# A change to a kernel

A Trainium2 kernel in raw Bass. Each change is traced through the code before it is run; then its result is given, and at the end why.

## The inputs

From the reference program:

~~~python
D_MODEL = 1024
BATCH = 1
SEQ = 512
DEPTH = 1
DEC_BATCH = 8
DEC_SEQ = 1
PAST_LEN = 4096
PAGE_SIZE = 128
MIX_WIDTH = D_MODEL
GM_WIDTH = MIX_WIDTH // 2
CV_WIDTH = MIX_WIDTH - GM_WIDTH
GM_HEADS = 4
GM_HEAD_DIM = GM_WIDTH // GM_HEADS
CHUNK = 128
CV_GROUPS = 4
CONV_WIDTH = 31
IN_COLS = 2 * GM_WIDTH + 2 * CV_WIDTH
N_MEM = 256
XA_HEADS = 4
XA_HEAD_DIM = D_MODEL // XA_HEADS
N_GROUPS = 4
EXPERTS_PER_GROUP = 8
TOP_K_IN_GROUP = 2
EXPERT_FF = D_MODEL // 4
EPS = 1e-6
kernel_name = "hymba_gmlp_conformer_memxattn_hmoe_step"
~~~

The reference program's inputs, by name, type and shape:

~~~text
x_prompt: float32 [1, 512, 1024]
x_sample: float32 [8, 1, 1024]
mem_prompt: float32 [1, 256, 1024]
cache_conv: float32 [1, 8, 30, 512]
cache_mem_k: float32 [1, 8, 256, 4, 256]
cache_mem_v: float32 [1, 8, 256, 4, 256]
norm_mix_g: float32 [1, 1024]
w_in: float32 [1, 1024, 2048]
gm_ln_g: float32 [1, 4, 128]
gm_ln_b: float32 [1, 4, 128]
gm_ws: float32 [1, 4, 128, 128]
gm_bs: float32 [1, 4, 128]
conv_w: float32 [1, 31, 512]
conv_b: float32 [1, 512]
cv_ln_g: float32 [1, 512]
cv_ln_b: float32 [1, 512]
w_out: float32 [1, 1024, 1024]
norm_mem_g: float32 [1, 1024]
norm_xa_g: float32 [1, 1024]
xa_wq: float32 [1, 1024, 1024]
xa_wk: float32 [1, 1024, 1024]
xa_wv: float32 [1, 1024, 1024]
xa_wo: float32 [1, 1024, 1024]
norm_ffn_g: float32 [1, 1024]
router_g: float32 [1, 1024, 4]
router_g_b: float32 [1, 4]
router_e: float32 [1, 1024, 4, 8]
router_e_b: float32 [1, 4, 8]
exp_w1: float32 [1, 4, 8, 1024, 256]
exp_w3: float32 [1, 4, 8, 1024, 256]
exp_w2: float32 [1, 4, 8, 256, 1024]
final_norm_g: float32 [1024]
~~~

## The kernel

This version passes the check below. Parts that the changes do not touch are left out, as marked.

~~~python
from contextlib import ExitStack
import numpy as np
import concourse.bass as bass
from concourse import mybir
F32 = mybir.dt.float32
F32R = mybir.dt.float32r
I32 = mybir.dt.int32
ALU = mybir.AluOpType
ACT = mybir.ActivationFunctionType
AX_X = mybir.AxisListType.X
P = 128
D = 1024
KT_D = D // P
SEQ = 512
NS = 8
T = SEQ + NS
HT = T // 2
TILES = [(0, P), (P, P), (2 * P, P), (3 * P, P), (SEQ, NS)]
NT = len(TILES)
GM = 512
HEADS = 4
TAPS = 31
# ... lines 23 to 27 left out
NG, NE = 4, 8
EXPERTS = NG * NE
# ... lines 30 to 32 left out
SLOT_BYTES = 4 * CHUNK
RAW = 4
BAND = 32
# ... lines 36 to 58 left out
CAPS = [P // len(r) for r in ALL_ROUNDS for _ in r]
# ... lines 60 to 66 left out
def runs_of(values):
    out, at = [], 0
    while at < len(values):
        n, step = 1, values[at + 1] - values[at] if at + 1 < len(values) else 0
        while at + n < len(values) and values[at + n] == values[at + n - 1] + step:
            n += 1
        out.append((at, n, values[at], step))
        at += n
# ... lines 75 to 80 stand in the diff
          + [("wq", 0), ("kc", 0), ("wq", 1), ("kc", 1), ("wq", 2), ("wq", 3), ("wo", 0), ("kc", 2), ("wo", 1), ("kc", 3),
             ("kc", 4), ("vc", 3), ("kc", 5), ("kc", 6), ("vc", 0), ("vc", 1), ("vc", 2), ("kc", 7), ("vc", 4), ("vc", 5),
             ("vc", 6), ("vc", 7), ("wo", 2), ("wo", 3)])
SLOTS = 8
HOMES = {("wq", 0): 0, ("wq", 1): 1, ("wq", 2): 0, ("wq", 3): 1, ("wo", 0): 0, ("wo", 1): 1, ("wo", 2): 4, ("wo", 3): 5}
HOMES.update({("kc", i): 3 - i % 2 for i in range(8)})
# ... lines 87 to 93 left out
MM_ORDER = ([("w_in", i) for i in range(16)] + [("conv", 0), ("conv", 1)] + [("wk", i) for i in range(8)] + [("wv", i) for i in range(8)]
            + [("w_out", i) for i in range(8)]
            + [("wq", 0), ("wq", 1), ("wq", 2), ("score", 0), ("wq", 3), ("wq", 4), ("score", 1), ("wq", 5), ("wq", 6), ("score", 2),
               ("wq", 7), ("score", 3)]
            + [("pv", i) for i in range(4)] + [("wo",) + u for u in WO_UNITS])
MM_AT = {key: m for m, key in enumerate(MM_ORDER)}
TV_ORDER = ([f"x{j}" for j in range(NT - 1)] + ["cols_a", "cols_b", f"x{NT - 1}"] + ["rs0", "rs1", "ws", "cc0", "cc1"]
            + [f"v{j}" for j in range(NT)] + [f"mem{i}" for i in range(4)] + ["cs", "vs"] + [f"mix{h}" for h in range(4)]
            + ["lm0", "lm1", "kt0", "lv0", "lv1", "kt1", "kt2", "kt3"] + ["rs2", "rs3"]
# ... lines 103 to 109 stand in the diff
N_ROWS_A = 44
N_ROWS_B = TAPS * 4
def mm_after(n):
    kind, i = WEIGHTS[n]
    return MM_AT[("wo", 2 * i + 1, 1) if kind == "wo" else (kind, 2 * i + 1)] + 1
def trunk_kernel(nc, a, outs):
    (y_prompt, y_sample, conv_prompt, conv_sample, gmv_prompt, gmv_sample, mem_k_out, mem_v_out) = outs
    x_rows = nc.dram_tensor("x_rows", (T, D), F32, kind="Internal").ap()
    q_rows = nc.dram_tensor("q_rows", (HEADS, NS, XH_DIM), F32, kind="Internal").ap()
    y_rows = nc.dram_tensor("y_rows", (2 * T, D), F32, kind="Internal").ap()
    with ExitStack() as ctx:
        def sem(name):
            return ctx.enter_context(nc.semaphore(name))
# ... lines 123 to 129 left out
        def at(name, shape, dt, offset):
            return nc.alloc_sbuf_tensor_at(name, shape, dt, offset=offset)
# ... lines 132 to 134 left out
        extra_at = room(SLOT_BYTES)
# ... lines 136 to 139 left out
        ROW = 4 * T
        xh_at, xl_at, x_at, ch_at, cl_at = (room(8 * ROW) for _ in range(5))
        xT = at("xT", [P, 8, T], F32, x_at)
# ... lines 143 to 155 left out
        ident = sb("ident", [P, P])
        ones = sb("ones", [P, P])
# ... lines 158 to 169 left out
        s_at = room(2048 + 4 * 4 * NS * TAPS)
# ... lines 171 to 192 left out
        more = sb("more", [P, 1], I32)
# ... lines 194 to 197 left out
        cs = sb("cs", [P, 4, NS])
        fin_ss = sb("fin_ss", [P, NT])
        cHf = at("cHf", [P, 8, T], F32, ch_at)
        cLf = at("cLf", [P, 8, T], F32, cl_at)
        dw = [at(f"dw{i}", [P, 2, PE_TAPS, BAND], F32, o) for i, o in enumerate((extra_at, v_at))]
        conv_sq = at("conv_sq", [P, 4, T], F32, ch_at + 4 * ROW)
# ... lines 204 to 210 left out
        v_tok = at("v_tok", [P, 4, GM], F32, ch_at + 4 * ROW)
        u_act = cLf[:, 0:4, :]
        conv = cLf[:, 4:8, :]
        qT = cHf
        probs = [at(f"probs{i}", [P, 4, MEM], F32, glu_at + 4096 * i) for i in range(2)]
        qb = [at(f"qb{i}", [P, NS, XH_DIM], F32, o) for i, o in enumerate((extra_at, g1_at))]
        raw += [at(f"raw{RAW + i}", [P, CHUNK], F32, o) for i, o in enumerate((ch_at, ch_at + SLOT_BYTES, kT_at, extra_at))]
        pT = at("pT", [P, HEADS, 2, SEQ], F32, cl_at)
        q_s = at("q_s", [NS, D], F32, z_at)
        o_s = [at(f"o_s{g}", [P, D], F32, cl_at + 4096 * g) for g in range(2)]
# ... lines 221 to 227 stand in the diff
        fin_g = at("fin_g", [P, D], F32, xh_at + 4 * NT * D)
        r_at = [glu_at]
        def route(name, shape, dt=F32):
            o = r_at[0]
            r_at[0] += (4 * int(np.prod(shape[1:])) + 31) // 32 * 32
            assert r_at[0] <= rstd_at
            return at(name, shape, dt, o)
        r_bias = route("r_bias", [P, NG + EXPERTS])
        logits = route("logits", [P, NT, NG + EXPERTS])
# ... lines 237 to 239 left out
        g_ex = route("g_ex", [P, NT, NG])
        g_sum = route("g_sum", [P, NT])
        g_sel = route("g_sel", [P, NT, NG])
        e_all = route("e_all", [P, NT, NG, NE])
# ... lines 244 to 249 left out
        both = route("both", [P, NT, EXPERTS])
# ... lines 251 to 281 left out
        through = route("through", [P, EXPERTS])
# ... lines 283 to 324 left out
        mm_used = sem("mm_used")
        tv_ready = sem("tv_ready")
        tv_used = sem("tv_used")
        ta_ready = sem("ta_ready")
        ta_used = sem("ta_used")
# ... lines 330 to 340 left out
        diag_ready = sem("diag_ready")
        rs_ready = sem("rs_ready")
        z_act = sem("z_act")
        glu_ready = sem("glu_ready")
        dw_ready = sem("dw_ready")
        part_done = sem("part_done")
# ... lines 347 to 352 stand in the diff
        v_norm = sem("v_norm")
        v_ready = sem("v_ready")
        v_scaled = sem("v_scaled")
        a_ready = sem("a_ready")
        ttr_done = sem("ttr_done")
# ... lines 358 to 399 left out
        w13_in = [[sem(f"w13_in{i}_{h}") for i in range(RING)] for h in range(2)]
# ... lines 401 to 440 left out
        SOURCE = {"w_in": w2d["w_in"], "wk": w2d["xa_wk"], "wv": w2d["xa_wv"], "w_out": w2d["w_out"],
# ... lines 442 to 445 left out
        def values_done(eng, i):
            eng.wait_ge(tv_ready, TV_AT[f"or{i // 4}{i % 4 // 2}"] + 1)
        block = ctx.enter_context(nc.Block())
        @block.sync
        def _(sp):
            def load(c):
                kind, i = STREAM[c]
                slot = raw[HOME[c]]
                if BEFORE[c] is None:
                    if HOME[c] in (4, 5, 6):
                        sp.wait_ge(mm_ready, MM_AT[("score", 3)] + 1)
                    if HOME[c] == 7:
                        sp.wait_ge(kc_done, 6)
                else:
                    was, wi = STREAM[BEFORE[c]]
                    if was == "x":
                        sp.wait_ge(tv_ready, TV_AT[f"x{2 * wi + 1}"] + 1)
                        sp.wait_ge(ta_ready, TA_AT[f"x{2 * wi + 1}"] + 1)
# ... lines 464 to 466 left out
                    elif was == "mem":
                        sp.wait_ge(tv_ready, TV_AT["mem3"] + 1)
# ... lines 469 to 488 left out
                if kind == "w_out":
                    sp.dma_start(dst[:, 0:4, :], src[:, 0:4, :]).then_inc(landed[HOME[c]], 16)
                    for g in range(4):
                        rows = SOURCE[kind][GM + g * P:GM + (g + 1) * P, col:col + 256].rearrange("(r q) n -> q r n", q=BAND)
                        sp.dma_start(dst[g * BAND:(g + 1) * BAND, 4:8, :], rows).then_inc(landed[HOME[c]], 16)
# ... lines 494 to 498 left out
            for c in range(len(STREAM)):
# ... lines 500 to 510 left out
                if c == 16:
                    sp.wait_ge(ta_used, TA_AT["tail"] + 1)
# ... lines 513 to 518 left out
                if 17 <= c < 21:
                    h = c - 17
                    sp.wait_ge(mm_used, MM_AT[("wk", 2 * h + 1)] + 1)
                    sp.dma_start(mem_k_out[0, 0, :, h, :].rearrange("(t p) d -> p t d", p=P),
                                 zt[h % 2][:, 0:2 * XH_DIM].rearrange("p (t d) -> p t d", t=2)).then_inc(k_stored[h % 2], 16)
                if c == 24:
                    sp.wait_ge(mm_used, MM_AT[("wv", 7)] + 1)
# ... lines 526 to 548 left out
            sp.wait_ge(l_ready, W_AT[("wo", 3)] + 1)
            sp.wait_ge(tv_ready, TV_AT["so"] + 1)
            load_gate_up(2, 2)
            load_down(2, 2)
            sp.wait_ge(mm_ready, MM_AT[("wo", 5, 1)] + 1)
# ... lines 554 to 597 left out
            sp.dma_start(x2[0:NS, 4, :], x_rows[SEQ:T]).then_inc(x_back, 16)
# ... lines 599 to 601 left out
            rows = y_rows.rearrange("(t k) d -> t k d", k=2)
            for t, (t0, n) in enumerate(TILES):
                sp.dma_start(yr[t][0:n], rows[t0:t0 + n]).then_inc(yr_in[t], 16)
# ... lines 605 to 616 left out
        def _(act):
# ... lines 618 to 629 left out
            def take(name):
                assert TA_ORDER[ta_n[0]] == name
                ta_n[0] += 1
                act.wait_ge(ta_ready, ta_n[0])
                return ta[(ta_n[0] - 1) % 2]
            def split_h(n):
# ... lines 636 to 638 left out
                act.activation(w_h[n % 2][:], slot[:], ACT.Copy).then_inc(h_ready, 1)
            def square(k, n0):
                if n0 + k >= 2:
                    act.wait_ge(sq_added, n0 + k - 1)
                act.activation(zt[k % 2][:], xT[:, k, :], ACT.Square).then_inc(sq_ready, 1)
            def root(n):
                act.wait_ge(tv_used, TV_AT[("lv1", "rs3")[n]] + 1)
                act.activation(rstd[:], rstd[:], ACT.Sqrt).then_inc(rs_root, 1)
            for j, (t0, n) in enumerate(TILES):
                src = take(f"x{j}")
                act.activation(xT[:, 4:8, t0:t0 + n], src.rearrange("p (k t) -> p k t", k=4)[:, :, 0:n],
                               ACT.Copy).then_inc(ta_used, 1)
# ... lines 651 to 655 left out
            act.wait_ge(tv_used, TV_AT[f"x{NT - 1}"] + 1)
            act.wait_ge(ta_used, NT)
# ... lines 658 to 663 left out
            for n in range(8):
                if n >= 1:
                    split_h(n + 1)
                for m in (2 * n, 2 * n + 1):
                    if m in (2, 3, 6, 7):
                        g = {2: 0, 3: 1, 6: 2, 7: 3}[m]
                        act.wait_ge(mm_used, MM_AT[("w_in", m)] + 1)
                        act.activation(zt[g % 2][:], zt[g % 2][:], ACT.Sigmoid).then_inc(z_act, 1)
                    if m >= 8:
                        i = m - 8
                        act.wait_ge(mm_used, MM_AT[("w_in", m)] + 1)
                        dst = v_raw[:, i, :] if i < 4 else u_act[:, i - 4, :]
                        act.activation(dst, zt[i % 2][:], ACT.Gelu_apprx_tanh).then_inc(z_act, 1)
                    if m == 11:
                        src = take("tail")
                        act.activation(tail[:], src[0:PAST + NS, 0:GM], ACT.Copy).then_inc(ta_used, 1)
            act.wait_ge(v_mean, 1)
            act.activation(mv[:, :, :, 1], mv[:, :, :, 1], ACT.Sqrt).then_inc(v_root, 1)
            for i in range(4):
                act.wait_ge(tv_ready, TV_AT[f"mem{i}"] + 1)
# ... lines 684 to 698 left out
            for r in range(4):
                act.wait_ge(mm_ready, MM_AT[("conv", r // 2)] + 1)
                ins = act.activation(conv[:, r, 0:SEQ], mm[MM_AT[("conv", r // 2)] % 2][:, r % 2, :], ACT.Identity,
                                     bias=column("conv_b", r))
                ins.then_inc(conv_out, 1)
                if r % 2:
                    act.wait_ge(conv_out, r + 1)
                    act.sem_inc(mm_used, 1)
            act.wait_ge(m_mean, 2)
            for n in range(8, 16):
                split_h(n + 1)
                if n == 9:
                    for h in range(4):
                        act.wait_ge(a_ready, h + 1)
                        act.activation(cH[:, h, :], cLf[:, h, :], ACT.Copy).then_inc(xh_ready, 1)
                    act.wait_ge(tv_used, TV_AT["lm1"] + 1)
                    act.wait_ge(gmv_stored, 32)
                    act.activation(conv_sq[:], conv[:], ACT.Square).then_inc(sq_made, 1)
                if n == 10:
                    root(0)
                if n == 11:
                    act.wait_ge(conv_norm, 1)
                    for r in range(4):
                        act.activation(conv[:, r, :], conv[:, r, :], ACT.Silu, scale=column("cv_g", r),
                                       bias=column("cv_b", r)).then_inc(conv_out, 1)
                    for r in range(4):
                        act.wait_ge(conv_out, 4 + r + 1)
                        act.activation(cH[:, 4 + r, :], conv[:, r, :], ACT.Copy).then_inc(xh_ready, 1)
                for t in range(2):
# ... lines 728 to 730 left out
                    act.wait_ge(mm_ready, MM_AT[key] + 1)
                    if n < 12:
                        if h >= 2 and t == 0:
                            act.wait_ge(k_stored[h % 2], 16)
                            act.wait_ge(tv_ready, TV_AT[f"kt{h - 2}"] + 1)
# ... lines 736 to 738 left out
                    act.activation(dst, mm[MM_AT[key] % 2][:, 0, 0:MEM], ACT.Copy, scale=m_ss[:, t:t + 1]).then_inc(mm_used, 1)
            act.dma_start(router[:, :, 0:NG], a["router_g"][0].rearrange("(k p) g -> p k g", p=P)).then_inc(r_w_in, 16)
            act.dma_start(router[:, :, NG:], a["router_e"][0].rearrange("(k p) g e -> p k (g e)", p=P)).then_inc(r_w_in, 16)
            for n in range(16, 20):
                split_h(n + 1)
                for k in (2 * (n - 16), 2 * (n - 16) + 1):
                    act.wait_ge(mm_used, MM_AT[("w_out", k)] + 1)
# ... lines 746 to 753 left out
            def query_rows_out(h):
                src = take(f"qs{h}")
                act.activation(q_s[:, h * XH_DIM:(h + 1) * XH_DIM], src[0:NS, 0:XH_DIM], ACT.Copy).then_inc(ta_used, 1)
            def exps(h):
                act.wait_ge(p_max, h + 1)
                if h >= 2:
                    act.wait_ge(ta_ready, TA_AT[f"pt{h - 2}1"] + 1)
# ... lines 761 to 764 left out
                last.then_inc(mm_used, 1)
# ... lines 766 to 770 left out
            def probs_turned(h):
                for t in range(2):
                    src = take(f"pt{h}{t}")
                    act.activation(pT[:, h, t, :], src, ACT.Copy).then_inc(ta_used, 1)
            def values_out(h):
                m = MM_AT[("pv", h)]
                act.wait_ge(mm_ready, m + 1)
                act.activation(xH[:, 2 * h:2 * h + 2, 0:SEQ], mm[m % 2][:], ACT.Copy).then_inc(oh_ready, 1)
# ... lines 779 to 806 left out
            act.wait_ge(tv_ready, TV_AT["so"] + 1)
            act.dma_start(gk[:], a["norm_ffn_g"][0].rearrange("(p k) -> p k", k=KT_D)).then_inc(gk_in, 16)
            act.dma_start(r_bias[:, 0:NG], a["router_g_b"][0:1, :].broadcast_to([P, NG])).then_inc(r_in, 16)
            act.dma_start(r_bias[:, NG:], a["router_e_b"][0:1].rearrange("o g e -> o (g e)").broadcast_to(
                [P, EXPERTS])).then_inc(r_in, 16)
            act.activation(xH[:, :, SEQ:T], tv[TV_AT["so"] % 2][:, 0:8 * NS].rearrange("p (k s) -> p k s", k=8),
                           ACT.Copy).then_inc(oh_ready, 1)
            for k in range(8):
                if k in (2, 4):
# ... lines 816 to 824 stand in the diff
                for b in range(2):
                    src = take(f"t{j}{b}")
                    act.activation(x2[0:n, j, 512 * b:512 * b + 512], src[0:n, :], ACT.Copy).then_inc(ta_used, 1)
                act.wait_ge(ta_used, TA_AT[f"t{j}1"] + 1)
                act.dma_start(x_rows[t0:t0 + n, :], x2[0:n, j, :]).then_inc(x_stored, 16)
            act.wait_ge(g_dif, 1)
# ... lines 831 to 833 left out
            def columns_left(q, j, old=True):
# ... lines 835 to 837 left out
                for k in range(4):
                    last = act.activation(xeT[j][:, k, :], tv[0][:, k * P:(k + 1) * P], ACT.Copy, scale=gk[:, k:k + 1])
# ... lines 840 to 845 left out
            def y_left(q, j, scattered):
# ... lines 847 to 849 left out
                act.activation(ye[j][:, 0:512], mm[1][:, 0, :], ACT.Copy).then_inc(ya_ready, 1)
# ... lines 851 to 876 left out
        def _(dve):
            own_n = [0]
            def link(ins):
                own_n[0] += 1
                ins.then_inc(own, 1)
                dve.wait_ge(own, own_n[0])
            tv_n = [0]
            def take(name):
                assert TV_ORDER[tv_n[0]] == name, (name, TV_ORDER[tv_n[0]])
                tv_n[0] += 1
                dve.wait_ge(tv_ready, tv_n[0])
                return tv[(tv_n[0] - 1) % 2]
# ... lines 889 to 898 left out
            def mean(n):
                for b in range(2):
                    src = take((f"lv{b}", f"rs{2 + b}")[n])
                    dve.tensor_scalar(rstd[:, b, :], src[:, 0:HT], 1.0 / (GM, D)[n], EPS, ALU.mult, ALU.add).then_inc(tv_used, 1)
# ... lines 903 to 907 left out
            dve.memset(ones[:], 1.0).then_inc(dve_made, 1)
# ... lines 909 to 934 left out
            dve.wait_ge(tv_used, TV_AT[f"x{NT - 1}"] + 1)
            dve.wait_ge(ta_used, NT)
# ... lines 937 to 946 left out
            for j, (_, n) in enumerate(TILES):
                dve.tensor_scalar(diag[0:n, j, 0:n], ident[0:n, 0:n], tok_ss[0:n, j:j + 1], None, ALU.mult).then_inc(diag_ready, 1)
            for k in range(5, 8):
                moving_l(k, k + 1, "mix_g")
            for b in range(2):
                src = take(f"rs{b}")
                dve.tensor_copy(rstd[:, b, :], src[:, 0:HT]).then_inc(tv_used, 1)
            split_l(1)
            dve.wait_ge(tv_used, TV_AT["rs1"] + 1)
# ... lines 956 to 962 left out
            def samples_conv(i):
# ... lines 964 to 967 left out
                dve.tensor_reduce(cs[:, i, :], conv_s[:, i], AX_X, ALU.add).then_inc(convs_done, 1)
# ... lines 969 to 983 left out
            def gate(g):
                dve.wait_ge(z_act, g + 1)
                dve.wait_ge(mm_used, MM_AT[("w_in", LINEAR[g])] + 1)
# ... lines 987 to 990 left out
            for n in range(8):
                if n >= 1:
                    split_l(n + 1)
                for m in (2 * n, 2 * n + 1):
# ... lines 995 to 1006 left out
                    dve.tensor_tensor(dst.rearrange("p (b t) -> p b t", b=2), src, rstd[:], ALU.mult).then_inc(mm_used, 1)
# ... lines 1008 to 1021 left out
                    if m >= 12:
                        for j in ((0, 1), (2, 3), (4,), ())[m - 12]:
                            t0, n_t = TILES[j]
# ... lines 1025 to 1029 left out
                            dve.wait_ge(tv_used, TV_AT[f"v{j}"] + 1)
# ... lines 1031 to 1057 left out
            def keys_in(h):
                src = take(f"kt{h}")
# ... lines 1060 to 1062 left out
            def gated_mix(h):
                src = take(f"mix{h}")
# ... lines 1065 to 1068 left out
                dve.wait_ge(tv_used, TV_AT[f"mix{h}"] + 1)
                dve.wait_ge(z_act, 8 + h + 1)
                link(dve.tensor_tensor(u_act[:, h, 0:SEQ], u_act[:, h, 0:SEQ], tmp, ALU.mult))
                dve.tensor_tensor(u_act[:, h, SEQ:T], u_act[:, h, SEQ:T], vsT[:, h, :], ALU.mult).then_inc(a_ready, 1)
            def over_rows(x):
                return x.rearrange("p (o t) -> p o t", o=1).broadcast_to([P, 4, HT])
            src = take("cs")[:, 0:4 * NS].rearrange("p (r s) -> p r s", r=4)
# ... lines 1076 to 1081 stand in the diff
                if n == 8:
                    src = take("vs")
                    for h in range(HEADS):
                        last = dve.tensor_scalar(vsT[:, h, :], src[:, h * NS:(h + 1) * NS], ws00[:, h:h + 1],
                                                 bs_all[:, h, 0:1], ALU.mult, ALU.add)
                    last.then_inc(tv_used, 1)
                    dve.wait_ge(tv_used, TV_AT["vs"] + 1)
                    for h in range(HEADS):
                        gated_mix(h)
                    for b in range(2):
                        src = take(f"lm{b}")
                        part = conv[:, :, b * HT:(b + 1) * HT]
                        dve.scalar_tensor_tensor(part, over_rows(src[:, 0:HT]), -1.0 / GM, part, ALU.mult, ALU.add).then_inc(tv_used, 1)
                if n == 9:
# ... lines 1096 to 1101 stand in the diff
                    mean(0)
                    whole = rstd[:].rearrange("p b t -> p (b t)").rearrange("p (o t) -> p o t", o=1).broadcast_to([P, 4, T])
                    dve.tensor_tensor(conv[:], conv[:], whole, ALU.mult).then_inc(conv_norm, 1)
                if n == 12:
                    for i in range(4):
                        dve.wait_ge(xh_ready, 20 + i + 1)
                        dve.tensor_tensor(cL[:, 4 + i, :], conv[:, i, :], cH[:, 4 + i, :].bitcast(F32), ALU.subtract).then_inc(xl_ready, 1)
            dve.wait_ge(mm_used, MM_AT[("w_out", 0)])
            for n in range(16, 20):
                split_l(n + 1)
                for k in (2 * (n - 16), 2 * (n - 16) + 1):
                    src = mm_take(("w_out", k))[:, :, 0:HT]
                    xk = xT[:, k, :].rearrange("p (b t) -> p b t", b=2)
                    dve.tensor_tensor(xk, src, xk, ALU.add).then_inc(mm_used, 1)
# ... lines 1116 to 1120 left out
            def router_scaled():
# ... lines 1122 to 1124 left out
                dve.tensor_tensor(router[:], router[:], fg, ALU.mult).then_inc(rg_ready, 1)
            def queries(k):
                src = mm_take(("wq", k))[:, :, 0:HT]
                dve.tensor_tensor(qT[:, k, :].rearrange("p (b t) -> p b t", b=2), src, rstd[:], ALU.mult).then_inc(mm_used, 1)
# ... lines 1129 to 1132 left out
            def score_sums(h):
                dve.wait_ge(mm_used, MM_AT[("score", h)] + 1)
# ... lines 1135 to 1153 left out
            def values_low(h):
                m = MM_AT[("pv", h)]
                dve.wait_ge(oh_ready, h + 1)
                dve.tensor_tensor(xL[:, 2 * h:2 * h + 2, 0:SEQ], mm[m % 2][:], xH[:, 2 * h:2 * h + 2, 0:SEQ].bitcast(F32),
                                  ALU.subtract).then_inc(mm_used, 1)
            def residual(k, b):
                src = mm_take(("wo", k, b))[:, 0, 0:HT]
                xk = xT[:, k, b * HT:(b + 1) * HT]
                dve.tensor_tensor(xk, src, xk, ALU.add).then_inc(mm_used, 1)
# ... lines 1163 to 1201 left out
            dve.wait_ge(tv_used, TV_AT["ss"] + 1)
# ... lines 1203 to 1216 left out
            dve.tensor_tensor(xL[:, :, SEQ:T], src, xH[:, :, SEQ:T].bitcast(F32), ALU.subtract).then_inc(tv_used, 1)
# ... lines 1218 to 1234 left out
            W = NG + EXPERTS
# ... lines 1236 to 1242 left out
            dve.wait_ge(tv_used, TV_AT["lg"] + 1)
# ... lines 1244 to 1247 left out
            dve.tensor_tensor(g_ex[:], g_log, over(g_max[:], NG), ALU.subtract).then_inc(g_dif, 1)
# ... lines 1249 to 1302 left out
            dve.wait_ge(tv_used, TV_AT["pos"] + 1)
# ... lines 1304 to 1336 left out
            dve.wait_ge(tv_used, TV_AT["ids"] + 1)
# ... lines 1338 to 1428 left out
        def _(pe):
# ... lines 1430 to 1436 left out
            def open_ta(name):
                assert TA_ORDER[ta_n[0]] == name, (name, TA_ORDER[ta_n[0]])
                if ta_n[0] >= 2:
                    pe.wait_ge(ta_used, ta_n[0] - 1)
                ta_n[0] += 1
                return ta[(ta_n[0] - 1) % 2]
            def open_mm(key):
                m = MM_AT[key]
                if m >= 2:
                    pe.wait_ge(mm_used, m - 1)
                return mm[m % 2]
            def turn(out, src, n=P):
                return pe.transpose(out, src, ident[0:n, 0:n])
# ... lines 1450 to 1469 left out
            def sums():
                pe.wait_ge(sq_added, 8)
                for b in range(2):
                    out = open_tv(f"rs{2 + b}")
                    pe.matmul(out[:, 0:HT], ones[:], sumsq[:, b * HT:(b + 1) * HT], start=True, stop=True).then_inc(tv_ready, 1)
            pe.wait_ge(pool_made, 2)
            pe.wait_ge(dve_made, 1)
            for j, (t0, n) in enumerate(TILES):
                if j == NT - 1:
                    pe.wait_ge(params_in, 16 * 9)
                    out = open_tv("cols_a")
                    turn(out[:, 0:N_ROWS_A], rows_a[:], N_ROWS_A).then_inc(tv_ready, 1)
                    out = open_tv("cols_b")
                    turn(out[:, 0:N_ROWS_B], rows_b[:], N_ROWS_B).then_inc(tv_ready, 1)
# ... lines 1484 to 1490 left out
            def token_norms():
                pe.wait_ge(diag_ready, NT)
                for b in range(2):
# ... lines 1494 to 1499 left out
                    last.then_inc(tv_ready, 1)
# ... lines 1501 to 1525 left out
            for m in range(2, 16):
                project("w_in", m, xH, xL)
                if m == 3:
# ... lines 1529 to 1532 left out
                    last.then_inc(tv_ready, 1)
                    pe.wait_ge(rows_in, 32)
                    for c in range(2):
# ... lines 1536 to 1538 left out
                        last.then_inc(tv_ready, 1)
# ... lines 1540 to 1545 left out
                if m >= 12:
                    if m == 12:
                        pe.wait_ge(z_act, 8)
                    for j in ((0, 1), (2, 3), (4,), ())[m - 12]:
                        t0, n = TILES[j]
# ... lines 1551 to 1553 left out
                        last.then_inc(tv_ready, 1)
            def mem_turned(i):
# ... lines 1556 to 1561 left out
                last.then_inc(tv_ready, 1)
            MEM_AT = {V_TAPS + 6: 2, V_TAPS + 8: 3}
            def conv_taps():
# ... lines 1565 to 1569 left out
                for k in range(V_TAPS, TAPS):
                    if k in MEM_AT:
                        mem_turned(MEM_AT[k])
                    if k == TAPS - 1:
                        pe.wait_ge(part_done, 4 * V_TAPS)
                        for r in range(4):
                            rows = slice(r * BAND, (r + 1) * BAND)
                            for c in range(4):
                                pe.matmul(out[r // 2][c * BAND:(c + 1) * BAND, r % 2, :], ident[rows, rows],
                                          conv[rows, c, 0:SEQ], start=False, stop=False)
                    for r in range(4):
                        rows = slice(r * BAND, (r + 1) * BAND)
                        for c in range(4):
                            last = pe.matmul(out[r // 2][c * BAND:(c + 1) * BAND, r % 2, :], dw[c // 2][rows, c % 2, k - V_TAPS, :],
                                             glu[rows, c, k:k + SEQ], start=k == V_TAPS, stop=k == TAPS - 1)
                        if k == TAPS - 1 and r % 2:
                            last.then_inc(mm_ready, 1)
                pe.wait_ge(convs_done, 4)
                o = open_tv("cs")
                for r in range(4):
                    for c in range(4):
                        last = pe.matmul(o[c * BAND:(c + 1) * BAND, r * NS:(r + 1) * NS],
# ... lines 1592 to 1603 stand in the diff
                    for t in range(2):
                        c = t * XH_DIM + kk * P
                        last = turn(out[:, (2 * kk + t) * P:(2 * kk + t + 1) * P], zt[h % 2][:, c:c + P])
                last.then_inc(tv_ready, 1)
            conv_taps()
            pe.wait_ge(tv_used, TV_AT["mem3"] + 1)
            for n in range(8, 16):
# ... lines 1611 to 1620 left out
                if n == 8:
                    pe.wait_ge(v_ready, NT)
                    out = open_tv("vs")
                    for h in range(HEADS):
                        last = turn(out[:, h * NS:(h + 1) * NS], v_s[0:NS, h * P:(h + 1) * P], NS)
                    last.then_inc(tv_ready, 1)
                    for h in range(HEADS):
                        out = open_tv(f"mix{h}")
                        for c in range(4):
# ... lines 1630 to 1644 stand in the diff
                pe.wait_ge(mm_used, MM_AT[("wq", 2 * h + 1)] + 1)
                out = open_ta(f"qs{h}")
                for kk in range(2):
                    last = turn(out[0:NS, kk * P:(kk + 1) * P], qT[:, 2 * h + kk, SEQ:T])
                last.then_inc(ta_ready, 1)
            def scores(h):
# ... lines 1651 to 1657 left out
            def turned_probs(h):
                pe.wait_ge(p_ready, h + 1)
                for t in range(2):
                    out = open_ta(f"pt{h}{t}")
                    for j in range(4):
                        last = turn(out[:, j * P:(j + 1) * P], probs[h % 2][:, j, t * P:(t + 1) * P])
                    last.then_inc(ta_ready, 1)
            def values(h):
                out = open_mm(("pv", h))
                pe.wait_ge(ta_used, TA_AT[f"pt{h}1"] + 1)
# ... lines 1668 to 1687 left out
            def half_of_wo(k, b):
# ... lines 1689 to 1695 left out
                for kk in range(8):
                    if (k, b) == (0, 0):
                        pe.wait_ge(mm_used, MM_AT[("pv", kk // 2)] + 1)
# ... lines 1699 to 1715 left out
            for t in range(2):
                last = turn(out[0:R, t * P:(t + 1) * P], s_sc[:, t, :])
            last.then_inc(tv_ready, 1)
# ... lines 1719 to 1721 left out
            for t in range(2):
                last = turn(out[:, t * R:(t + 1) * R], s_p[:, t * P:(t + 1) * P], R)
            last.then_inc(tv_ready, 1)
            half_of_wo(3, 0)
            pe.wait_ge(tv_used, TV_AT["sp"] + 1)
            out_s = [None, None]
            for i in range(8):
                if i % 2 == 0:
                    out_s[i % 4 // 2] = open_tv(f"or{i // 4}{i % 4 // 2}")
                last = sample_values(i)
                if i % 2:
# ... lines 1733 to 1749 stand in the diff
                for k in range(8):
                    last = pe.matmul(out[:, k, 4 * g:4 * g + 4], o_s[g][:, k * P:(k + 1) * P], ident[:, 0::BAND],
                                     start=True, stop=True)
            last.then_inc(tv_ready, 1)
            pe.wait_ge(tv_used, TV_AT["so"] + 1)
            pe.wait_ge(route_made, 2)
            out = open_tv("con")
            pe.matmul(out[0:EXPERTS, 0:1], key_row[0:1, :], ones[0:1, 0:1], start=True, stop=True)
            pe.matmul(out[0:EXPERTS, 1:2], first_row[0:1, :], ones[0:1, 0:1], start=True, stop=True)
            pe.matmul(out[0:EXPERTS, 2:3], cap_row[0:1, :], ones[0:1, 0:1], start=True, stop=True).then_inc(tv_ready, 1)
            todo = []
# ... lines 1761 to 1781 stand in the diff
                    out = open_ta(f"t{j}{b}")
                    for k in range(4):
                        last = turn(out[0:n, k * P:(k + 1) * P], xT[:, 4 * b + k, t0:t0 + n])
                    last.then_inc(ta_ready, 1)
            pe.wait_ge(who_ready, 1)
            pe.wait_ge(mm_used, len(MM_ORDER))
            pe.matmul(mm[0][:, 0, 0:EXPERTS], ones[:], run_sum[:, 3, :], start=True, stop=False)
            pe.matmul(mm[0][:, 0, 0:EXPERTS], ones[0:NS, :], both[0:NS, 4, :], start=False, stop=True)
            pe.matmul(mm[0][0:EXPERTS, 0, EXPERTS:EXPERTS + 1], run_sum[:, 3, :], ones[:, 0:1], start=True, stop=False)
            pe.matmul(mm[0][0:EXPERTS, 0, EXPERTS:EXPERTS + 1], both[0:NS, 4, :], ones[0:NS, 0:1], start=False,
                      stop=True).then_inc(route_by_pe, 1)
            pe.wait_ge(route_by_dve, ROUTE_BY_DVE["less"])
            pe.matmul(mm[0][:, 1, 0:EXPERTS], ones[0:EXPERTS, :], less[:], start=True, stop=True).then_inc(route_by_pe, 1)
# ... lines 1795 to 1797 left out
            pe.matmul(out[:, EXPERTS:NT * EXPERTS], ones[:], run_sum[:].rearrange("p t e -> p (t e)"), start=False,
                      stop=True).then_inc(tv_ready, 1)
# ... lines 1800 to 1810 left out
            def in_bands(out, hot, ready):
# ... lines 1812 to 1818 left out
                last.then_inc(tv_ready, 1)
# ... lines 1820 to 1822 left out
            pe.matmul(out[:, 0:LIST], parts[0][:], band[:], start=True, stop=True).then_inc(tv_ready, 1)
# ... lines 1824 to 1826 left out
            pe.matmul(out[:, 0:LIST], parts[1][:], band[:], start=True, stop=True).then_inc(tv_ready, 1)
            def gathered_columns(q, j, gathers):
                pe.wait_ge(xe_landed[j], 16 * gathers)
                rows = xe[j][:].rearrange("s (p k) -> s k p", k=KT_D)
# ... lines 1831 to 1848 left out
            def act_columns(q, old=True):
# ... lines 1850 to 1852 left out
                rows = gated[:].rearrange("s (p k) -> s k p", k=2)
# ... lines 1854 to 1874 left out
            pe.wait_ge(ta_used, len(TA_ORDER))
# ... lines 1876 to 1895 left out
        def _(pool):
# ... lines 1897 to 1899 left out
            pool.memset(ident[:], 0.0).then_inc(pool_made, 1)
# ... lines 1901 to 1927 left out
            for h in range(HEADS):
                pool.wait_ge(ta_used, TA_AT[f"qs{h}"] + 1)
# ... lines 1930 to 1935 left out
            pool.wait_ge(ta_ready, TA_AT["pt31"] + 1)
# ... lines 1937 to 1958 left out
            pool.wait_ge(tv_ready, TV_AT["r2"] + 1)
            pool.memset(xe[0][:], 0.0).then_inc(xe_zero, 1)
            pool.memset(xe[1][:], 0.0).then_inc(xe_zero, 1)
            def gather(j, index):
                pool.indirect_dma_start(out=xe[j][:], out_offset=None, in_=x_rows,
                                        in_offset=bass.IndirectOffsetOnAxis(ap=index, axis=0),
                                        bounds_check=T - 1, oob_is_err=False).then_inc(xe_landed[j], 16)
# ... lines 1966 to 2020 left out
~~~

## The check

Each version is built for the chip and then run in the instruction-level simulator with its race detector on. The run must end, and the outputs must be finite and agree with the reference within bounds. A version can fail by a data race, a semaphore race, a deadlock, NaN or inf, wrong values, a read of memory that it has not written, or a refusal by the build. The simulator fills memory that was never written with NaN and refuses most reads of bytes that still belong to an earlier tile. The race detector takes semaphore waits and drains, with what follows from them, as order. Queue order serves between TensorE's matmuls and transposes, except in the row-tile case below; on another engine it does not order a compute instruction's write after an earlier compute instruction's read, whatever the distance. It also counts as data races, when nothing orders them, two engines on one PSUM bank and 32-partition quadrant, reads included; two matmuls from different row tiles of one tiling mode into one bank and quadrant; and two Pool instructions in which different Q7 cores both read or both write the same 16 partitions, the cores being counted from each operand's start partition. A wait on an engine's compute instruction covers its earlier compute instructions. Most reads of SBUF or PSUM bytes last written under another tensor's name are refused, padding included.

## Change 1, to the kernel above

~~~diff
--- before.py
+++ after.py
@@ -75,6 +75,8 @@
     return out
     return out
 SCALE = float(XH_DIM) ** -0.5
+LOGIT_HALVES = [(0, 2 * P), (2 * P, T - 2 * P)]
+LOGIT_BAND = P // 2
 W_IN_COLS = [1024, 1536, 1280, 1792, 512, 768, 0, 256]
 STREAM = ([("x", 0), ("x", 1)] + [("w_in", i) for i in range(8)] + [("mem", 0)]
           + [("wk", i) for i in range(4)] + [("wv", i) for i in range(4)] + [("w_out", i) for i in range(4)]
@@ -103,7 +105,7 @@
             + ["ss", "sp", "or00", "or01", "or10", "or11", "so", "con", "r2", "lg", "pos", "list", "ids", "rs_list", "rs_ids"])
 TV_AT = {key: v for v, key in enumerate(TV_ORDER)}
 TA_ORDER = ([f"x{j}" for j in range(NT)] + ["tail"]
-            + ["qs0", "qs1", "pt00", "pt01", "qs2", "pt10", "pt11", "qs3", "pt20", "pt21", "pt30", "pt31", "lg0", "lg1"]
+            + ["qs0", "qs1", "pt00", "pt01", "qs2", "pt10", "pt11", "qs3", "pt20", "pt21", "pt30", "pt31", "lg"]
             + [f"t{j}{b}" for j in range(NT) for b in range(2)])
 TA_AT = {key: a for a, key in enumerate(TA_ORDER)}
 ROWS_A = {"mix_g": 0, "mem_g": 8, "xa_g": 16, "ffn_g": 24, "conv_b": 32, "cv_g": 36, "cv_b": 40}
@@ -221,7 +223,9 @@
         ttr_out = at("ttr_out", [P, MEM], F32, s_at)
         s_p = at("s_p", [NS * HEADS, MEM], F32, s_at + 1024)
         router = at("router", [P, KT_D, NG + EXPERTS], F32, s_at + 4096)
-        lg_rows = at("lg_rows", [NG + EXPERTS, T], F32, s_at)
+        lg_rows = at("lg_rows", [LOGIT_BAND + NG + EXPERTS, LOGIT_HALVES[1][1]], F32, s_at)
+        ch_pair = at("ch_pair", [P, 2, T], F32, extra_at)
+        ch_sum = at("ch_sum", [P, T], F32, extra_at + 2 * ROW)
         mem_junk = at("mem_junk", [P, D], F32, kT_at + 4096)
         v_junk = at("v_junk", [P, D], F32, ch_at)
         x2 = at("x2", [P, NT, D], F32, xh_at)
@@ -347,6 +351,7 @@
         conv_out = sem("conv_out")
         sq_made = sem("sq_made")
         conv_norm = sem("conv_norm")
+        ch_added = sem("ch_added")
         convs_done = sem("convs_done")
         v_mean = sem("v_mean")
         v_root = sem("v_root")
@@ -816,9 +821,11 @@
                     split_h(25 + k // 2)
                 act.wait_ge(mm_used, MM_AT[("wo", k, 1)] + 1)
                 square(k, 8)
-            for b in range(2):
-                src = take(f"lg{b}")
-                act.activation(lg_rows[:, b * HT:(b + 1) * HT], src[0:NG + EXPERTS, 0:HT], ACT.Copy).then_inc(ta_used, 1)
+            src = take("lg")
+            for b, (_, n) in enumerate(LOGIT_HALVES):
+                rows = slice(b * LOGIT_BAND, b * LOGIT_BAND + NG + EXPERTS)
+                last = act.activation(lg_rows[rows, 0:n], src[rows, 0:n], ACT.Copy)
+            last.then_inc(ta_used, 1)
             act.wait_ge(tv_used, TV_AT["r2"] + 1)
             act.activation(rs5[:], rs5[:], ACT.Sqrt).then_inc(r_root, 1)
             for j, (t0, n) in enumerate(TILES):
@@ -1076,6 +1083,12 @@
             b = ROWS_A["conv_b"]
             bias = cols_a[:, b:b + 4].rearrange("p (r o) -> p r o", o=1).broadcast_to([P, 4, NS])
             dve.tensor_tensor(conv[:, :, SEQ:T], src, bias, ALU.add).then_inc(tv_used, 1)
+            def groups_added(of):
+                link(dve.tensor_tensor(ch_pair[:], of[:, 0:2, :], of[:, 2:4, :], ALU.add))
+                dve.tensor_tensor(ch_sum[:], ch_pair[:, 0, :], ch_pair[:, 1, :], ALU.add).then_inc(ch_added, 1)
+            dve.wait_ge(tv_used, TV_AT["cs"] + 1)
+            dve.wait_ge(conv_out, 4)
+            groups_added(conv)
             for n in range(8, 16):
                 if n != 10:
                     split_l(n + 1)
@@ -1096,6 +1109,8 @@
                     for h in range(HEADS):
                         dve.wait_ge(xh_ready, 16 + h + 1)
                         dve.tensor_tensor(cL[:, h, :], cLf[:, h, :], cH[:, h, :].bitcast(F32), ALU.subtract).then_inc(xl_ready, 1)
+                    dve.wait_ge(sq_made, 1)
+                    groups_added(conv_sq)
                 if 9 <= n < 13:
                     keys_in(n - 9)
                 if n == 9:
@@ -1592,12 +1607,10 @@
                                          ident[:, r * BAND:(r + 1) * BAND], cs[:, c, :],
                                          start=True, stop=True)
                 last.then_inc(tv_ready, 1)
-            def channel_sums(name, of):
+            def channel_sums(name):
                 for b in range(2):
                     o = open_tv(f"{name}{b}")
-                    for r in range(4):
-                        last = pe.matmul(o[:, 0:HT], ones[:], of[:, r, b * HT:(b + 1) * HT], start=r == 0, stop=r == 3)
-                    last.then_inc(tv_ready, 1)
+                    pe.matmul(o[:, 0:HT], ones[:], ch_sum[:, b * HT:(b + 1) * HT], start=True, stop=True).then_inc(tv_ready, 1)
             def keys_turned(h):
                 out = open_tv(f"kt{h}")
                 for kk in range(2):
@@ -1630,15 +1643,14 @@
                             last = pe.matmul(out[:, c * P:(c + 1) * P], v_tok[:, c, h * P:(h + 1) * P], wsT[:, h, :],
                                              start=True, stop=True)
                         last.then_inc(tv_ready, 1)
-                    pe.wait_ge(conv_out, 4)
-                    pe.wait_ge(tv_used, TV_AT["cs"] + 1)
-                    channel_sums("lm", conv)
+                    pe.wait_ge(ch_added, 1)
+                    channel_sums("lm")
                 if 9 <= n < 13:
                     pe.wait_ge(mm_used, MM_AT[("wk", 2 * (n - 9) + 1)] + 1)
                     keys_turned(n - 9)
                 if n == 9:
-                    pe.wait_ge(sq_made, 1)
-                    channel_sums("lv", conv_sq)
+                    pe.wait_ge(ch_added, 2)
+                    channel_sums("lv")
             for k in range(8):
                 project("w_out", k, cH, cL, (lambda kk: pe.wait_ge(xl_ready, 8 + kk + 1)) if k == 0 else None)
             def query_rows(h):
@@ -1733,17 +1745,16 @@
                     last.then_inc(tv_ready, 1)
             W = NG + EXPERTS
             logit = []
-            def logits_of(k, b):
-                if (k, b) == (0, 0):
+            def logits_of(k):
+                if k == 0:
                     pe.wait_ge(rg_ready, 1)
-                    logit.extend((open_ta("lg0"), open_ta("lg1")))
-                pe.wait_ge(mm_used, MM_AT[("wo", k, b)] + 1)
-                last = pe.matmul(logit[b][0:W, 0:HT], router[:, k, :], xT[:, k, b * HT:(b + 1) * HT],
-                                 start=k == 0, stop=k == 7)
+                    logit.append(open_ta("lg"))
+                pe.wait_ge(mm_used, MM_AT[("wo", k, 1)] + 1)
+                for b, (t0, n) in enumerate(LOGIT_HALVES):
+                    last = pe.matmul(logit[0][b * LOGIT_BAND:b * LOGIT_BAND + W, 0:n], router[:, k, :], xT[:, k, t0:t0 + n],
+                                     start=k == 0, stop=k == 7)
                 if k == 7:
                     last.then_inc(ta_ready, 1)
-            for k in range(4):
-                logits_of(k, 0)
             pe.wait_ge(tv_used, TV_AT["or11"] + 1)
             out = open_tv("so")[:, 0:8 * NS].rearrange("p (k s) -> p k s", k=8)
             for g in range(2):
@@ -1761,21 +1772,24 @@
             for k, b in WO_UNITS[4:]:
                 half_of_wo(k, b)
                 if todo:
-                    logits_of(*todo.pop())
-                todo.append((k, b))
+                    logits_of(todo.pop())
+                if b:
+                    todo.append(k)
             out = open_tv("r2")
             pe.wait_ge(sq_added, 15)
             for j, (t0, n) in enumerate(TILES):
                 pe.matmul(out[0:n, j:j + 1], sumsq[:, t0:t0 + n], ones[:, 0:1], start=True, stop=True)
-            logits_of(*todo.pop())
+            logits_of(todo.pop())
             pe.wait_ge(sq_ready, 16)
             for j, (t0, n) in enumerate(TILES):
                 last = pe.matmul(out[0:n, NT + j:NT + j + 1], zt[1][:, t0:t0 + n], ones[:, 0:1], start=True, stop=True)
             last.then_inc(tv_ready, 1)
             out = open_tv("lg")
-            pe.wait_ge(ta_used, TA_AT["lg1"] + 1)
+            pe.wait_ge(ta_used, TA_AT["lg"] + 1)
             for j, (t0, n) in enumerate(TILES):
-                last = turn(out[0:n, j * W:(j + 1) * W], lg_rows[:, t0:t0 + n], W)
+                b = int(t0 >= LOGIT_HALVES[1][0])
+                c, rows = t0 - LOGIT_HALVES[b][0], slice(b * LOGIT_BAND, b * LOGIT_BAND + W)
+                last = pe.transpose(out[0:n, j * W:(j + 1) * W], lg_rows[rows, c:c + n], ident[rows, rows])
             last.then_inc(tv_ready, 1)
             for j, (t0, n) in enumerate(TILES):
                 for b in range(2):
~~~

### Trace

1. The diff, hunk by hunk.
- Constants: `LOGIT_HALVES = [(0, 256), (256, 264)]`, `LOGIT_BAND = 64`.
- `TA_ORDER`: `lg0`, `lg1` become one entry `lg`; the list shrinks from 30 to 29 entries.
- `lg_rows` becomes [100, 264] at `s_at`. New are `ch_pair` [128, 2, 520] at `extra_at` and `ch_sum` [128, 520] at `extra_at + 2 * ROW`.
- New semaphore `ch_added`.
- ScalarE: one `take("lg")`, two copies (partitions 0:36 and 64:100), one `ta_used` increment.
- VectorE: `groups_added(conv)` before the `n` loop, behind `tv_used` and `conv_out`.
- VectorE: `groups_added(conv_sq)` at `n == 9`, behind `sq_made`.
- TensorE: `channel_sums` is one matmul per half on `ch_sum`.
- TensorE: waits on `conv_out`, `tv_used`, `sq_made` replaced by `ch_added` 1 and 2.
- TensorE: `logits_of(k)` writes both halves into one `ta` bank; four early calls removed.
- TensorE: `todo` holds only units with `b == 1`; the `lg` transposes read `lg_rows[rows]` with `ident[rows, rows]`.

2. Bytes of the new names. `ROW = 4 * 520 = 2080`. `ch_pair` covers `extra_at` +0..4160 and `ch_sum` +4160..6240. The printed tenants are `dw[0]` ([P, 2, PE_TAPS, 32]), `qb[0]` (8 × 256 × 4 = 8192 bytes) and `raw[7]`. The 6240 bytes stay inside what `qb[0]` already spans. `lg_rows` is 1056 bytes per partition, down from 2080, so it ends well before `router` at `s_at + 4096`.

3. Does the first `ch_pair` write overtake TensorE's reads of `dw[0]`? The last read is the tap matmul at `k == TAPS - 1`; `last.then_inc(mm_ready, 1)` fires at `r = 1` and `r = 3`. ScalarE at `r = 3` runs `act.wait_ge(mm_ready, MM_AT[("conv", 1)] + 1)` and then raises `conv_out` to 4. VectorE has `dve.wait_ge(conv_out, 4)` before `groups_added(conv)`, so every `dw` read, and the write before it, precedes the add. The inputs are covered as well: `conv[:, r, 0:SEQ]` by `conv_out` 4, and `conv[:, :, SEQ:T]` by `tv_used >= TV_AT["cs"] + 1`. Lines 136 to 139, which may place another name at `extra_at`, are left out.

4. First round of sums. `link` orders the `ch_pair` write before its read. The second add raises `ch_added` to 1, and TensorE waits for it before reading `ch_sum[:, 0:260]` and `[:, 260:520]`. Summing the four groups and then 128 partitions gives the same total as four accumulated matmuls, up to fp32 rounding. Does the in-place centring `scalar_tensor_tensor(part, ...)` overwrite `conv` while the add still reads it? `link` waited for that read to complete, and `take("lm0")` follows later in the stream.

5. Can the new VectorE waits close a cycle? `conv_out` 4 needs only the conv matmuls and ScalarE's loop, which precedes its `split_h(9)`; the conv matmuls come before `cs`, which VectorE has already taken. At `n == 9`, ScalarE runs `split_h(10)`, the four `cH` copies, waits for `tv_used` past `lm1` and `gmv_stored` 32, then squares. VectorE's preceding waits on `xh_ready` 17..20 already put it past those copies, and `lm1` was consumed at `n == 8`. TensorE at `n == 9` issues `kt0` before `pe.wait_ge(ch_added, 2)`, and VectorE reaches `groups_added(conv_sq)` without needing `kt0`. The store behind `gmv_stored` is in lines left out; the printed waits form no cycle.

6. Second round: write after read. `ch_pair` was last read by the add that raised `ch_added` to 1. TensorE waited for that value, then raised `tv_ready` for `lm0` and `lm1`, which VectorE took at `n == 8`. That chain orders both the `ch_pair` rewrite and the `ch_sum` rewrite after their readers. `conv_sq` is read behind `sq_made >= 1`. The two increments of `ch_added` come from one engine, and the second lies behind TensorE's pass of the first wait, so value 1 can be met only by the first.

7. Removed wait `pe.wait_ge(sq_made, 1)` and its consequences. The VectorE scaling `conv *= whole` must follow ScalarE's Square read of `conv`; VectorE now waits on `sq_made` itself. `conv_sq` shares `ch_at + 4 * ROW` with `cH[:, 4:8]`, written by ScalarE at `n == 11` behind `conv_norm >= 1`, which VectorE raises after the linked read of `conv_sq`. Later tenants of `extra_at`: `qb[0]` is filled by the Pool queue behind `ta_used >= TA_AT["qs0"] + 1`, and that chain starts at a TensorE transpose issued after the `lv` matmuls, so the `ch_sum` reads are done by then.

8. Logit bank. Half 0 writes partitions 0..35, columns 0:256 (quadrants 0 and 1). Half 1 writes partitions 64..99, columns 0:264 (quadrants 2 and 3; 1056 bytes, inside one bank). Do two open groups clear each other's bits? The Trainium skill, PSUM — Partial Sum Buffer, states that a first matmul clears bits over the bank only in the quadrants it writes, ⌈36/32⌉ × 32 = 64 partitions from its start. The regions 0..63 and 64..127 are disjoint. Both matmuls contract over all 128 rows, so they sit in one row tile and differ only in column tile.

9. Does every `k` get its call, with `k = 0` first? The `WO_UNITS` definition is left out. The old code shows units 0..3 as `(0,0)..(3,0)` (`half_of_wo(3, 0)` and the removed loop), leaving twelve units with all eight `(k, 1)`. Each `(k, 1)` is pushed and then popped on the next trip, and the last by the final `pop()`. The old `start=k == 0` and `stop=k == 7` with a `ta_ready` increment needed `(0,1)` first and `(7,1)` last among the `b = 1` units. Half 0 reads tokens 0..255 and half 1 reads 256..519, so both `b` parts are needed. `mm_used >= MM_AT[("wo", k, 1)] + 1` covers `(k, 0)` when it comes earlier in `MM_ORDER`, an order that ScalarE's whole-row `square(k, 8)` relies on with the same wait.

10. `ta` slots. `lg` has index 18, slot 0; `open_ta` waits for `ta_used` 17. `t00` is index 19, slot 1, and `t01` is index 20, slot 0, waiting for `ta_used` 19, raised by the second `lg` copy, which covers the first. ScalarE reads only written PSUM, and TensorE is off that bank by `ta_ready` 19.

11. The `lg` transposes. For `j = 0, 1`: rows 0:36, columns 0 and 128. For `j = 2, 3, 4`: rows 64:100, `c = 0, 128, 256`, the last ending at 264; all these bytes were written under `lg_rows`. `ident[64:100, 64:100]` is a 36 × 36 identity. The outputs all go to the one `tv` tile: partitions 0..127 for `j = 0..3`, 0..7 for `j = 4`, columns `j * 36`. The Trainium skill, TensorE: Matmul & The Clock Gate, states that the row tile comes from the start partition of the SBUF operands. So `j = 1` runs in the row tile at 0 and `j = 2` in the row tile at 64, both with 36 rows and 128 output partitions, the same tiling mode. Is there a wait between them? The loop has none; the only increment is on `last`. Columns 36:72 and 72:108 lie in the same bank and the same four quadrants. The PSUM page warns that two TensorE writes from different row tiles into one bank and quadrant collide even though queue order holds, and the check counts that pair as a data race. The conv taps avoid this by ending each `r` on a different bank; here nothing separates the two tiles.

12. Weighing. Steps 3 to 10 close on printed waits, with the gaps noted. Step 11 leaves the pair `j = 1`, `j = 2` unordered on every schedule. A build refusal of the operands at partition 64 is less likely, since 64 is a legal tile position and both operands start there. The forecast is a data race on the `lg` bank of `tv`.

Verdict before the run: it fails with a data race (chance of passing: 17 in 100).

### Result

The version failed with a data race.

~~~text
PsumBankConflict: PSUM bank conflict (core 0): PE WRITE(ps2) and the earlier PE WRITE(ps2) both use PSUM bank 4, partitions 0-31, and nothing orders them: the earlier instruction is PE instruction #3033 and engine PE is only synchronized with PE instructions through #3026. PSUM collision: two Tensor Engine matmuls from different row tiles (stationary operands at SBUF partitions 0 and 64, tiling mode 64x128) write the same PSUM bank quadrant (partitions 0-127 and 0-127) without ordering. The PE array runs different row tiles of one tiling mode concurrently; on trn2 this is NRT error 1004 (PSUM_COLLISION) at 4 or more fp32 columns per matmul and silently wrong sums at 1-2 columns.
Prior Instruction I-6313 :  PE Matmult out=[dt.float32@ps2_set+36:[[1024, 128], [1, 36]]] in=[dt.float32@ident_65_set:[[128, 36], [1, 36]], dt.float32@lg_rows_134_set+128:[[264, 36], [1, 128]]] start_tensor_calc=True stop_tensor_calc=True is_transpose=True tile_size=(64, 128) tile_position=(0, 0) 
Current Instruction I-6314 :  PE Matmult out=[dt.float32@ps2_set+72:[[1024, 128], [1, 36]]] in=[dt.float32@ident_65_set+8256:[[128, 36], [1, 36]], dt.float32@lg_rows_134_set+16896:[[264, 36], [1, 128]]] start_tensor_calc=True stop_tensor_calc=True is_transpose=True tile_size=(64, 128) tile_position=(64, 0) 
~~~

## Trying a fix

Step 11 found this fault. `I-6313` is `j = 1` (`ps2_set+36`, `lg_rows` +128, tile position (0, 0)); `I-6314` is `j = 2` (+72, 16896 = 64 * 264, position (64, 0)). Bank 4 needs a completion wait between these row tiles; the synchronization stops at #3026.

~~~diff
--- before.py
+++ after.py
@@ -353,4 +353,5 @@
         conv_norm = sem("conv_norm")
         ch_added = sem("ch_added")
+        lg_half_turned = sem("lg_half_turned")
         convs_done = sem("convs_done")
         v_mean = sem("v_mean")
@@ -1790,4 +1791,7 @@
                 b = int(t0 >= LOGIT_HALVES[1][0])
                 c, rows = t0 - LOGIT_HALVES[b][0], slice(b * LOGIT_BAND, b * LOGIT_BAND + W)
+                if t0 == LOGIT_HALVES[1][0]:
+                    last.then_inc(lg_half_turned, 1)
+                    pe.wait_ge(lg_half_turned, 1)
                 last = pe.transpose(out[0:n, j * W:(j + 1) * W], lg_rows[rows, c:c + n], ident[rows, rows])
             last.then_inc(tv_ready, 1)
~~~

The increment sits on the `j = 1` transpose, and its completion covers `j = 0`, so the wait orders both before the three transposes from partition 64. Those three share one row tile. The wait depends on nothing later, so it cannot deadlock, and `tv_ready` keeps its count. One more semaphore must fit among the 256 on the core, of which some are reserved; the full tally is left out. A later fault hidden by this one, such as in routing lines left out, remains the larger risk. Chance of passing: 87 in 100.

The patched version passed the check.

The run confirms that one completion wait after the `j = 1` transpose removes the collision, and that the added semaphore fits; the patched version was not run on a chip. The patch cures the fault and keeps both parts of the change. It gives up only the overlap of the transposes from partition 0 with those from partition 64. No second fault showed, and the printed code shows no other place to mend.

## Why change 1 failed

The rule that decides the case is that row tiles of one tiling mode run concurrently, and queue order does not keep them off one bank and quadrant. It comes from the message and from the Trainium skill, PSUM — Partial Sum Buffer. Before the change, `turn(..., lg_rows[:, t0:t0 + n], W)` kept all five transposes in the row tile at partition 0. That page gives error 1004 at four or more fp32 columns, and these write 36, so a chip would be harmed too.

The trace in hindsight. Step 11 decided it. The result settles step 12's doubt: the build accepted operands at partition 64. Step 8's two logit groups in one bank remain in the patched version, which passed in the simulator. Steps 3, 5, 7 and 9 rested on left-out lines (the tenants of `extra_at`, the `gmv_stored` store, Pool's fill of `qb[0]`, `WO_UNITS`). The patched version keeps those parts as the change wrote them, and its run reported nothing against them, with the outputs within bounds.

To carry over. When a change alters the start partition or the row count of a matmul's or transpose's SBUF operands, or the bank that it writes, work out each instruction's row tile and check that no two from different row tiles of one tiling mode write one PSUM bank and quadrant without a completion wait or an explicit drain between them.
